# A change to a kernel

A Trainium2 kernel in Tile. Each change is traced through the code before it is run; then its result is given, and at the end why.

## The inputs

From the reference program:

~~~python
D_MODEL = 1024
BATCH = 1
SEQ = 256
DEPTH = 1
HEAD_DIM = 64
N_FOX_HEADS = 8
N_SB_HEADS = 8
FOX_WIDTH = N_FOX_HEADS * HEAD_DIM
SB_WIDTH = N_SB_HEADS * HEAD_DIM
LRU_WIDTH = D_MODEL
LRU_BLOCKS = 16
LRU_BLOCK_DIM = LRU_WIDTH // LRU_BLOCKS
CONV_WIDTH = 4
LRU_C = 8.0
N_BRANCHES = 3
N_EXPERTS = 32
TOP_K = 4
D_EXPERT = D_MODEL
SWIGLU_LIMIT = 7.0
SWIGLU_ALPHA = 1.702
Q_BLOCK = 128
EXPERT_BLOCK = 256
LN_EPS = 1e-5
DEEPNORM_ALPHA = (2.0 * DEPTH) ** 0.25
DEEPNORM_BETA = (8.0 * DEPTH) ** -0.25
IN_SIZES = (FOX_WIDTH, FOX_WIDTH, FOX_WIDTH, N_FOX_HEADS, SB_WIDTH, SB_WIDTH, SB_WIDTH, LRU_WIDTH, LRU_WIDTH)
IN_SPLITS = tuple(sum(IN_SIZES[:i + 1]) for i in range(len(IN_SIZES) - 1))
D_IN = sum(IN_SIZES)
kernel_name = 'hybrid_fox_stickbreak_rglru_moe_deepnorm'
~~~

The reference program's inputs, by name, type and shape:

~~~text
x: float32 [1, 256, 1024]
c: float32 [1, 1024]
w_ada: float32 [1, 1024, 6144]
b_ada: float32 [1, 6144]
ln1_g: float32 [1, 1024]
ln1_b: float32 [1, 1024]
w_in: float32 [1, 1024, 5128]
b_f: float32 [1, 8]
conv_w: float32 [1, 4, 1024]
conv_b: float32 [1, 1024]
lru_wa: float32 [1, 16, 64, 64]
lru_ba: float32 [1, 1024]
lru_wx: float32 [1, 16, 64, 64]
lru_bx: float32 [1, 1024]
lru_lambda: float32 [1, 1024]
w_gate: float32 [1, 1024, 3072]
b_gate: float32 [1, 3072]
w_pa: float32 [1, 512, 1024]
w_pb: float32 [1, 512, 1024]
w_pc: float32 [1, 1024, 1024]
w_o: float32 [1, 1024, 1024]
ln2_g: float32 [1, 1024]
ln2_b: float32 [1, 1024]
w_router: float32 [1, 1024, 32]
b_router: float32 [1, 32]
w_gu: float32 [1, 32, 1024, 2048]
b_gu: float32 [1, 32, 2048]
w_down: float32 [1, 32, 1024, 1024]
b_down: float32 [1, 32, 1024]
~~~

## The kernel

This version passes the check below. Parts that the changes do not touch are left out, as marked.

~~~python
from contextlib import ExitStack
import concourse.bass as bass
import concourse.tile as tile
from concourse import mybir
from concourse.bass import ds
from concourse._compat import with_exitstack
F32 = mybir.dt.float32
F32R = mybir.dt.float32r
I32 = mybir.dt.int32
U32 = mybir.dt.uint32
AF = mybir.ActivationFunctionType
OP = mybir.AluOpType
AX = mybir.AxisListType
PSUM = bass.MemoryType.PSUM
T = 256
D = 1024
NE = 32
CAP = 64
ALPHA = 2.0 ** 0.25
EPS = 1e-5
NEG = -1e30
BIG = 4096.0
RING = 5
GSLOT = 6
GROUP = 4
PAIR = 2
WB = 3
ADA = "00001" "1" "111000" "0000" "00" "1111" "0111" "01110111" "1111111111"
WFAT = 1
ROUND = (0, 2, 3, 1, 5, 7, 4, 6)
UNITS = ((0, 0), (1, 0), (0, 1), (1, 1), (0, 2), (0, 3), (1, 2), (1, 3))
HOME = {"low": (10, 11, 6, 1), "mid": (2, 3, 7, 8, 12, 4), "m1": (17, 18, 14, 15)}
PARTS = ((slice(0, 4),), (slice(0, 4),), (slice(0, 4),), (slice(0, 2), slice(2, 4)))
C_COND, C_S1, C_CW, C_CB, C_BA, C_BX, C_LAM, C_BG, C_BF, C_S2, C_L1 = 0, 8, 24, 56, 64, 72, 80, 88, 112, 113, 129
N_PCOL = 145
K_ID, K_ONE = 0, 128
K_SU, K_SL, K_MASK, K_I32, K_I64, K_II = 0, 128, 256, 512, 544, 608
N_CST, N_CST2 = 256, 672
@with_exitstack
def hybrid_layer_kernel(ctx: ExitStack, tc: tile.TileContext, a: dict, dbg=None):
    nc = tc.nc
    V, S, PE, POOL = nc.vector, nc.scalar, nc.tensor, nc.gpsimd
    def dump(name, ap):
        if dbg is not None and name in dbg:
            nc.sync.dma_start(dbg[name], ap)
    pers = ctx.enter_context(tc.tile_pool(name="pers", bufs=1))
    span = ctx.enter_context(tc.tile_pool(name="span", bufs=1))
    def banks(pool, sizes):
        return lambda tag, name: pool.tile([128, 512], F32, tag=tag, name=name, bufs=sizes[tag])
    def mm(out, lhsT, rhs, start, stop):
        PE.matmul(out, lhsT, rhs, start=start, stop=stop)
    last_load = [None]
    NOSYNC = mybir.DependencyInfo(mybir.DependencyClass.NoSync, mybir.DependencyReason.DATA)
    def after(i, j):
        tc.add_manual_dep(i.ins, j.ins.name, NOSYNC, reason="order")
        return i
    def load(src, name="raw"):
        r = ring.tile([128, 2048], F32, tag="raw", name=name)
        shape = src.shape
        v = r if len(shape) == 2 else r.rearrange("p (a b) -> p a b", a=shape[1])
        last_load[0] = nc.sync.dma_start(v, src)
        return r
    def load_later(out, src):
        after(nc.sync.dma_start(out, src), last_load[0])
    def halves(n, name):
        w = wp.tile([128, 4096], F32R, tag="w", name=name)
        return w[:, :n], w[:, n:2 * n]
    def split(raw, behind=()):
        wh, wl = halves(2048, "w")
        raws = raw if isinstance(raw, list) else [raw]
        w = 2048 // len(raws)
        for n, r in enumerate(raws):
            c = slice(n * w, (n + 1) * w)
            i = S.activation(wh[:, c], r, AF.Copy)
            j = V.tensor_tensor(wl[:, c], r, wh[:, c].bitcast(F32), op=OP.subtract)
            for ins, b in zip((i, j), behind):
                if b is not None:
                    after(ins, b)
        return wh, wl
    def split_to(hi, lo, src):
        return S.activation(hi, src, AF.Copy), V.tensor_tensor(lo, src, hi.bitcast(F32), op=OP.subtract)
    p1 = ExitStack()
    low = p1.enter_context(tc.tile_pool(name="low", bufs=1))
    ring = p1.enter_context(tc.tile_pool(name="ring", bufs=RING))
    mid = p1.enter_context(tc.tile_pool(name="mid", bufs=1))
    wp = p1.enter_context(tc.tile_pool(name="wp", bufs=WB))
    m1 = p1.enter_context(tc.tile_pool(name="m1", bufs=1))
    pools = {"low": low, "mid": mid, "m1": m1}
    home = {i: pools[n] for n, places in HOME.items() for i in places}
    ps1 = p1.enter_context(tc.tile_pool(name="ps1", bufs=1, space=PSUM))
    bank = banks(ps1, {"g": 2, "a": 2, "b": 2, "m": 2})
    def f4(i, name, dt=F32):
        return home.get(i, m1).tile([128, 1024], dt, tag=f"s{i}", name=name)
    def small(shape, name, dt=F32):
        return m1.tile(shape, dt, tag=name, name=name)
# ... lines 96 to 99 left out
    cst = pers.tile([128, N_CST], F32, name="cst")
# ... lines 101 to 103 left out
    cst2 = pers.tile([128, N_CST2 - K_I32], F32, name="cst2")
    ident = cst[:, K_ID:K_ID + 128]
    ones = cst[:, K_ONE:K_ONE + 128]
    SU, SL = tri[:, :128], tri[:, 128:]
    iota32, iota64, II = cst2[:, 0:32], cst2[:, 32:96], cst2[:, 96:160]
    xs = [span.tile([128, D], F32, tag=f"x{t}", name=f"x{t}") for t in range(2)]
# ... lines 110 to 112 left out
    br = pers.tile([128, NE], F32, name="br")
    def col(c, n=1):
        return pcol[:, c:c + n]
    cond = pers.tile([128, 8], F32, name="cond")
    V_t = pers.tile([128, 8], F32, name="cond_t")
# ... lines 118 to 122 left out
    def four(t):
        return t.rearrange("p (f t) -> p f t", f=4)
    def kt(*tiles):
        return lambda k: tiles[k // 4][:, k % 4, :]
    def ada_acc(vec, acc, halves=False):
        for j in range(4):
            raw = load(a["w_ada"][vec, j]).rearrange("p (k c) -> p k c", k=2)
            n = 2 if halves and j == 3 else 1
            for h in range(n):
                c = slice(h * D // n, (h + 1) * D // n)
                for i in range(2):
                    k = 2 * j + i
                    if k == 0:
                        V.tensor_scalar(acc[:, c], raw[:, i, c], cond[:, 0:1], None, op0=OP.mult)
                    else:
                        V.scalar_tensor_tensor(acc[:, c], raw[:, i, c], cond[:, k:k + 1], acc[:, c],
                                               op0=OP.mult, op1=OP.add)
            yield
    def col_sums(acc, p, h):
        mm(p, acc[:, h * 128:(h + 1) * 128], ones[:, 0:1], True, True)
# ... lines 143 to 155 left out
    sh1 = pers.tile([128, 16], F32, name="sh1")
    V.tensor_tensor(sh1[:, 0:8], pada[:, 0:8], col(C_S1, 8), op=OP.add)
    hh = span.tile([128, 8, T], F32R, tag="hh", name="hh")
    hl = span.tile([128, 8, T], F32R, tag="hl", name="hl")
    for b in range(4):
# ... lines 161 to 169 left out
        split_to(hh[:, k:k + 2, :], hl[:, k:k + 2, :], hf)
    hx = (lambda k: hh[:, k, :], lambda k: hl[:, k, :])
    dump("hf", hh.bitcast(F32))
    def bcast(slot, i, name):
        t = f4(slot, name)
        load_later(t, a["bvec"][i:i + 1, :].to_broadcast([128, D]))
        return t
    def ada_row(vec, out, bi, plus, slot, col_out=None):
# ... lines 178 to 180 left out
        for n in range(2):
            p = bank("m", "pa")
            c = slice(512 * n, 512 * n + 512)
            mm(p, ones, acc[:, c], True, True)
            V.scalar_tensor_tensor(out[:, c], p, plus, out[:, c], op0=OP.add, op1=OP.add)
        if col_out is not None:
            p = bank("m", "pac")
            for h in range(8):
# ... lines 189 to 192 left out
    s2c = pers.tile([128, 16], F32, name="s2c")
    def ada_rest():
        rows["g2p"] = span.tile([128, D], F32, tag="g2p", name="g2p")
        yield from ada_row(5, rows["g2p"], 3, 1.0, 0)
        rows["G2"] = f4(16, "G2")
        yield from ada_row(4, rows["G2"], 2, 1.0, GSLOT, s2c[:, 8:16])
        rows["B2"] = f4(0, "B2")
        yield from ada_row(3, rows["B2"], 1, 0.0, 1, s2c[:, 0:8])
        rows["g1p"] = f4(9, "g1p")
        yield from ada_row(2, rows["g1p"], 0, 1.0, 17)
        V.tensor_scalar(rows["g1p"], rows["g1p"], 0.5, None, op0=OP.mult)
        yield
    rest = ada_rest()
    ada_n = [0]
    def ada_step():
        ada_n[0] += 1
        if ADA[ada_n[0]] == "1":
            next(rest, None)
    def proj_T(w, x, nk, p, off):
        wh, wl = (t.rearrange("p (k c) -> p k c", k=nk) for t in w)
        n = 0
        for u, y in ((wh, x[0]), (wh, x[1]), (wl, x[0])):
            for k in range(nk):
                mm(p, u[:, k, off:off + 128], y(k), n == 0, n == 3 * nk - 1)
                n += 1
    def proj_pair(src):
        w = split(load(src))
        p = bank("g", "pp")
        for f in range(2):
            proj_T(w, hx, 8, p[:, f * T:(f + 1) * T], f * 128)
        return p
    def proj_tok(src):
        wh, wl = (t.rearrange("p (k c) -> p k c", k=8) for t in split(load(src)))
        p = bank("g", "pt")
        for t in range(2):
            n = 0
            for x, w in ((hh, wh), (hl, wh), (hh, wl)):
                for k in range(8):
                    mm(p[:, t * 256:(t + 1) * 256], x[:, k, t * 128:(t + 1) * 128], w[:, k, :],
                       n == 0, n == 23)
                    n += 1
        return p
# ... lines 235 to 251 left out
    cl = pers.tile([128, 8], F32, name="cl")
    cm = pers.tile([128, 8], F32, name="cm")
# ... lines 254 to 258 left out
    cp = pers.tile([128, 8], F32, name="cp")
    cn = pers.tile([128, 8], F32, name="cn")
    V.tensor_scalar(cp, cl, 4.0, None, op0=OP.mult)
    V.tensor_scalar(cn, cl, -4.0, None, op0=OP.mult)
    hb = pers.tile([128, 16], F32, name="hb")
    V.tensor_scalar(hb, col(C_BA, 16), 0.5, None, op0=OP.mult)
    hbg = pers.tile([128, 24], F32, name="hbg")
# ... lines 266 to 268 left out
    def fox(h, qa, ka):
        hs = slice(64 * (h % 2), 64 * (h % 2) + 64)
        ft = h // 2
        p = bank("a", "fs")
# ... lines 273 to 280 left out
        st = m1.tile([128, 8], F32, tag="st", name="st", bufs=4)
# ... lines 282 to 294 left out
    def attend(h, w, v, o):
        hs = slice(64 * (h % 2), 64 * (h % 2) + 64)
        c = slice(64 * h, 64 * h + 64)
        mm(o[hs, :T], v[:, 0, c], w[:, :256], True, False)
        mm(o[hs, 128:T], v[:, 1, c], w[:, 256:384], False, True)
    def forget():
        wfh, wfl = (w.rearrange("p (k c) -> p k c", k=8) for w in halves(1024, "wf"))
        rf = ring.tile([128, 8, 128], F32, tag="raw", name="rf")
# ... lines 303 to 319 left out
        FT = small([128, T], "FT")
        V.memset(fe, 1.0)
        V.tensor_tensor_scan(FT, fe, fy, 0.0, OP.mult, OP.add)
        FS = small([128, T], "FS", F32R)
# ... lines 324 to 327 left out
        Fq = pers.tile([128, 2, 8], F32, name="Fq")
# ... lines 329 to 331 left out
        negid = pers.tile([128, 8], F32R, name="negid")
# ... lines 333 to 348 left out
    def stick(h, qb, kb):
        hs = slice(64 * (h % 2), 64 * (h % 2) + 64)
        ft = h // 2
        p = bank("a", "bs")
        mm(p[:, :256], kb[hs, ft, :128], qb[hs, ft, :], True, True)
        mm(p[:, 256:384], kb[hs, ft, 128:], qb[hs, ft, 128:], True, True)
        n = slice(0, 384)
        l = da[:, h % 2, n]
        S.activation(l, p[:, n], AF.Abs)
# ... lines 358 to 407 left out
    for q in range(2):
        r, i, th = (f4(s, n) for s, n in zip(((7, 8, 9), (0, 1, 17))[q], ("r", "i", "th")))
        lru.append((r, i, th))
        for u in range(2):
            pr, pi = bank("a", "pr"), bank("b", "pi")
            for f in range(2):
                ft = 4 * q + 2 * u + f
                p, c = slice(f * T, f * T + T), slice((2 * u + f) * T, (2 * u + f) * T + T)
                mm(pr[:, p], wab[:, ft, :], xv[q][:, c], True, True)
                mm(pi[:, p], wxb[:, ft, :], xv[q][:, c], True, True)
# ... lines 418 to 422 left out
    for q, (r, i, th) in enumerate(lru):
# ... lines 424 to 427 left out
        for f in range(4):
            c = slice(f * T, f * T + T)
            V.tensor_tensor_scan(th[:, c], r[:, c], i[:, c], 0.0, OP.mult, OP.add)
    mg = [four(f4(2 + q, f"merged{q}")) for q in range(2)]
    def merged(f0):
        return mg[f0 // 4][:, f0 % 4:f0 % 4 + 2, :]
    def project(x, src, nk, i):
        nf = 16 // nk
        w = split(load(src[i]))
        for f2 in range(nf // 2):
            p = bank("g", "pm")
            for f in range(2):
                proj_T(w, x, nk, p[:, f * T:(f + 1) * T], (2 * f2 + f) * 128)
            yield i * nf + 2 * f2, p.rearrange("p (f t) -> p f t", f=2)
# ... lines 442 to 451 left out
    for q, (r, i, th) in enumerate(lru):
# ... lines 453 to 455 left out
        split_to(och, ocl, four(th))
        oc.append((och, ocl))
    dump("oc", oc[0][0].bitcast(F32))
    tgu = f4(18, "tgu").rearrange("p (b c) -> p b c", b=2)
    last_tanh = [None]
    def gate_pair(b, i, out):
        p = proj_pair(a["w_gate"][4 * b + i])
        for f in range(2):
            c = 8 * b + 2 * i + f
            last_tanh[0] = after(S.activation(out[:, f, :], p[:, f * T:(f + 1) * T], AF.Tanh, scale=0.5,
                                              bias=hbg[:, c:c + 1]), end_sqrt)
        ada_step()
    for i in range(4):
        t = tgu[:, i % 2].rearrange("p (f t) -> p f t", f=2)
        gate_pair(0, i, t)
        V.scalar_tensor_tensor(merged(2 * i), t, 1.0, merged(2 * i), op0=OP.add, op1=OP.mult)
    def add_branch(b, x, src, nk):
        for q in range(2):
            tg = four(f4(14 + q, "tg4"))
# ... lines 475 to 477 left out
            for i in range(q * nch, (q + 1) * nch):
                for f0, pv in project(x, src, nk, i):
                    u = tgu[:, (f0 // 2) % 2].rearrange("p (f t) -> p f t", f=2)
                    fq = f0 - 4 * q
# ... lines 482 to 496 left out
    gbc = pers.tile([128, 16], F32, name="gbc")
# ... lines 498 to 511 left out
    for b in range(4):
        f = slice(2 * (b % 2), 2 * (b % 2) + 2)
        split_to(mhl[b // 2][0][:, f, :], mhl[b // 2][1][:, f, :], merged(2 * b))
    mx_ = kt(mhl[0][0], mhl[1][0]), kt(mhl[0][1], mhl[1][1])
    stats = [small([128, 4, 6], f"stats{t}") for t in range(2)]
    lg = small([128, 2, NE], "lg")
    mx = pers.tile([128, 2, 8], F32, name="mx")
    ix = pers.tile([128, 2, 8], U32, name="ix")
    ixf = pers.tile([128, 2, 8], F32, name="ixf")
    gt = pers.tile([128, 2, 4], F32, name="gt")
    sm = pers.tile([128, 4], F32, name="sm")
    sel = pers.tile([128, 2, NE], F32, name="sel")
    gate = pers.tile([128, 2, NE], F32, name="gate")
    pos = pers.tile([128, 2, NE], F32, name="pos")
    h2h = span.tile([128, 2, D], F32R, tag="hh", name="h2h")
    h2l = span.tile([128, 2, D], F32R, tag="hl", name="h2l")
    def exp_ln(i):
        return after(S.preload_act_table_set("natural_log_exp_and_others"), i)
    def norm_cols(st, name, table):
        mv = pers.tile([128, 6], F32, name=name)
        V.bn_aggr(mv[:, 0:2], st)
        V.tensor_scalar(mv[:, 1:2], mv[:, 1:2], EPS, None, op0=OP.add)
        after(S.activation(mv[:, 2:3], mv[:, 1:2], AF.Ln), table)
        S.activation(mv[:, 3:4], mv[:, 2:3], AF.Exp, scale=-0.5)
        V.tensor_tensor(mv[:, 4:5], mv[:, 3:4], mv[:, 3:4], op=OP.mult)
        V.scalar_tensor_tensor(mv[:, 4:5], mv[:, 4:5], mv[:, 1:2], mv[:, 3:4], op0=OP.mult, op1=OP.mult)
        V.tensor_scalar(mv[:, 4:5], mv[:, 4:5], -0.5, None, op0=OP.mult)
        V.scalar_tensor_tensor(mv[:, 3:4], mv[:, 3:4], 1.5, mv[:, 4:5], op0=OP.mult, op1=OP.add)
        return mv
# ... lines 541 to 544 left out
    rT = [f4(14 + t, "rT").rearrange("p (k c) -> p k c", k=8) for t in range(2)]
    h2s = [f4((5, 13)[t], "h2") for t in range(2)]
    def unit(t, j):
        if j not in wo:
            wo[j] = [w.rearrange("p (k c) -> p k c", k=8) for w in split(load(a["w_o"][j]))]
        p = bank("g", "py")
        n = 0
        for x, w in ((mx_[0], wo[j][0]), (mx_[1], wo[j][0]), (mx_[0], wo[j][1])):
            for k in range(8):
                mm(p[:, :256], x(k)[:, t * 128:(t + 1) * 128], w[:, k, :], n == 0, n == 23)
                n += 1
        c = slice(256 * j, 256 * j + 256)
        u = small([128, 256], "uo")
        V.tensor_tensor(u, p[:, :256], g1p[:, c], op=OP.mult)
# ... lines 559 to 565 left out
    def route(t):
# ... lines 567 to 576 left out
        oh = m1.tile([128, 4, NE], F32, tag=f"oh{t}", name="oh")
# ... lines 578 to 586 left out
        for n in range(2):
            c = slice(512 * n, 512 * n + 512)
            V.scalar_tensor_tensor(h2s[t][:, c], xs[t][:, c], mv[:, 0:1], G2[:, c], op0=OP.subtract, op1=OP.mult)
        for n in range(2):
            c = slice(512 * n, 512 * n + 512)
            V.scalar_tensor_tensor(h2s[t][:, c], h2s[t][:, c], mv[:, 3:4], B2[:, c], op0=OP.mult, op1=OP.add)
            split_to(h2h[:, t, c], h2l[:, t, c], h2s[t][:, c])
        V.tensor_scalar(sm[:, t:t + 1], mx[:, t, 0:1], -1.0, None, op0=OP.mult)
        ends[:] = [S.activation(gt[:, t, :], mx[:, t, 0:4], AF.Exp, bias=sm[:, t:t + 1], accum_out=sm[:, 2 + t:3 + t])]
        V.reciprocal(sm[:, t:t + 1], sm[:, 2 + t:3 + t])
        V.tensor_scalar(gt[:, t, :], gt[:, t, :], sm[:, t:t + 1], None, op0=OP.mult)
        V.tensor_tensor(oh, oh, gt[:, t, :, None].to_broadcast([128, 4, NE]), op=OP.mult)
        V.tensor_reduce(gate[:, t, :], oh.rearrange("p j e -> p e j"), axis=AX.X, op=OP.add)
    for t, j in UNITS:
        unit(t, j)
        if j == 3:
            route(t)
    dump("gate", gate)
    dump("pos", pos)
    p1.close()
    m2 = ctx.enter_context(tc.tile_pool(name="m2", bufs=1, reuse_waits="tile"))
    ps2 = ctx.enter_context(tc.tile_pool(name="ps2", bufs=1, space=PSUM, reuse_waits="tile"))
    bank = banks(ps2, {"g": 4, "y": 2, "m": 2})
    def flat(tag, name):
        return m2.tile([128, 512], F32, tag=tag, name=name, bufs={"gs": 2, "y": 3}[tag])
    def big(n, name):
        return m2.tile([128, 4 * D], F32, tag=f"b{n}", name=name)
    for n in range(8):
        big(n, "place")
    m2.tile([128, 2, GROUP, CAP], F32R, tag="P", name="place", bufs=2)
    chunk = [0]
    def place_of(name):
        chunk[0] += 1
        return big(ROUND[(chunk[0] - 1) % len(ROUND)], name)
    def load_chunk(src):
        r = place_of("raw")
        nc.sync.dma_start(r, src.rearrange("p r c -> p (r c)"))
        return r
    def gu_chunk(e, q):
        return load_chunk(a["w_gu"][e, q])
    def down_chunk(e, j):
        return load_chunk(a["w_down"][e, j])
    def pair_tile(name):
        return m2.tile([128, 8, 2, CAP], F32, tag="xg", name=name, bufs=3)
    pair_tile("place")
    ahead = {(0, q): gu_chunk(0, q) for q in range(4)}
    bge = m2.tile([128, NE, 16], F32, name="bge")
    g2c = m2.tile([128, 512], F32, name="g2c")
    rows4 = m2.tile([128, D], F32, name="rows4")
    ahead.update({(1, q): gu_chunk(1, q) for q in range(4)})
    nc.sync.dma_start(bge, a["b_gu_f"])
    for i in range(4):
        nc.sync.dma_start(rows4[32 * i:32 * i + 1, :], a["bvec"][4 + i:5 + i, :])
    acc = xs
    def spread(i, n):
        p = bank("m", "prow")
        mm(p, ones[32 * i:32 * i + 1, :], rows4[32 * i:32 * i + 1, n * 512:(n + 1) * 512], True, True)
        return p
    xg = {}
    def columns_on_halves():
        for n in range(2):
            V.tensor_copy(g2c[64 * n:64 * n + 64, :], g2p[64 * n:64 * n + 64, 512 * n:512 * n + 512])
            yield
    def gather(g):
        es = range(g * GROUP, (g + 1) * GROUP)
        P = m2.tile([128, 2, GROUP, CAP], F32R, tag="P", name="P", bufs=2)
        for t in range(2):
            V.tensor_tensor(P[:, t], iota64[:, None, :].to_broadcast([128, GROUP, CAP]),
                            pos[:, t, es[0]:es[0] + GROUP, None].to_broadcast([128, GROUP, CAP]), op=OP.is_equal)
            yield
        pairs = [pair_tile("xg") for _ in range(GROUP // 2)]
        for i, e in enumerate(es):
            xg[e] = (pairs[i // 2], P, i)
        n = GROUP * CAP
        for k in range(8):
            p = bank("m", "pgx")
            c = slice(k * 128, (k + 1) * 128)
            for i, src in enumerate((h2h, h2l)):
                for t in range(2):
                    mm(p[:, :n], src[:, t, c], P[:, t].rearrange("p e s -> p (e s)"), i == t == 0, i == t == 1)
            for i, x in enumerate(pairs):
                S.activation(x[:, k].rearrange("p e s -> p (e s)"), p[:, i * 2 * CAP:(i + 1) * 2 * CAP], AF.Copy)
            yield
    Gs = {}
    def place(e):
        _, P, i = xg[e]
        pgt = m2.tile([128, 2, 2, CAP], F32, tag="pgt", name="pgt", bufs=1)
        for t in range(2):
            V.tensor_scalar(pgt[:, t], P[:, t, i, None, :].bitcast(F32).to_broadcast([128, 2, CAP]),
                            gate[:, t, e:e + 1], None, op0=OP.mult)
        p = bank("m", "pG")
        for t in range(2):
            PE.transpose(p[:, t * 128:(t + 1) * 128], pgt[:, t].rearrange("p h s -> p (h s)"), ident)
        G = m2.tile([128, T], F32, tag="G", name="G", bufs=3)
        S.activation(G, p[:, :T], AF.Copy)
        Gs[e] = G
        yield
    def lo_hi(n):
        return slice(64 * n, 64 * n + 64)
    def up(e, gu, k):
        x, _, i = xg[e]
        if k % 2 == 0 and (e, k // 2) not in ahead:
            ahead[e, k // 2] = gu_chunk(e, k // 2)
        w = ahead[e, k // 2]
        for n in range(2):
            for h in range(2):
                c = (k % 2) * 2 * D + h * D + n * 512
                mm(gu[n][lo_hi(h), :], x[:, k, i % 2, :], w[:, c:c + 512], k == 0, k == 7)
    def evacuate(gu):
        gs = [flat("gs", "gs") for _ in range(2)]
        for n in range(2):
            S.activation(gs[n], gu[n], AF.Copy)
        return gs
    acts = {}
    def swiglu(e, gs):
        act = m2.tile([128, 8, CAP], F32, tag="act", name="act", bufs=2)
        for n in range(2):
            p = bank("m", "pT")
            for f in range(4):
                PE.transpose(p[:, f * 128:(f + 1) * 128], gs[n][:, f * 128:(f + 1) * 128], ident)
            yield
            pv = p.rearrange("p (f i s) -> p i f s", f=4, i=2)
            t = m2.tile([128, 2, 4, CAP], F32, tag="t", name="t", bufs=1)
            for i in range(2):
                b = bge[:, e, 8 * i + 4 * n:8 * i + 4 * n + 4]
                V.tensor_tensor(t[:, i], pv[:, i], b[:, :, None].to_broadcast([128, 4, CAP]), op=OP.add)
            V.tensor_scalar(t[:, 0], t[:, 0], 7.0, None, op0=OP.min)
            sg = m2.tile([128, 4, CAP], F32, tag="sg", name="sg", bufs=2)
            S.activation(sg, t[:, 0], AF.Sigmoid, scale=1.702)
            yield
            V.tensor_scalar(t[:, 1], t[:, 1], 7.0, -7.0, op0=OP.min, op1=OP.max)
            V.scalar_tensor_tensor(t[:, 1], t[:, 1], 1.0, t[:, 0], op0=OP.add, op1=OP.mult)
            yield
            V.tensor_tensor(act[:, 4 * n:4 * n + 4, :], sg, t[:, 1], op=OP.mult)
            acts[e] = act
            yield
    def down(e, f, yp):
        if f % 4 == 0:
            ahead[e, "d"] = down_chunk(e, f // 4)
        w = ahead[e, "d"]
        for n in range(2):
            c = (f % 4) * D + n * 512
            mm(yp[lo_hi(n), :], acts[e][:, f, :], w[:, c:c + 512], f == 0, f == 7)
    def down_out(yp):
        y = flat("y", "y")
        V.tensor_tensor(y, yp, g2c, op=OP.mult)
        return y
    def load_last():
        e, raw = NE - 1, []
        for n in range(2):
            r = place_of("rawl").rearrange("p (f c) -> p f c", f=8)
            for j in range(2):
                for q in PARTS[2 * n + j]:
                    nc.sync.dma_start(r[:, 4 * j + q.start:4 * j + q.stop, :],
                                      a["w_down"][e, j, :, q, n * 512:(n + 1) * 512])
            raw.append(r)
        return raw
    def down_last(pend, raw):
        e = NE - 1
        yp = [bank("m", f"yp{n}") for n in range(2)]
        p = [[bank("g", f"pC{t}") for t in range(2)] for n in range(2)]
        for n in range(2):
            for i, (G, z) in enumerate(pend):
                for t in range(2):
                    mm(p[n][t], G[lo_hi(n), t * 128:(t + 1) * 128], z[lo_hi(n), :], i == 0, False)
        for n in range(2):
            c = slice(n * 512, (n + 1) * 512)
            for f in range(8):
                mm(yp[n][lo_hi(f % 2), :], acts[e][:, f, :], raw[n][:, f, :], f < 2, f > 5)
            y = flat("y", "yl")
            V.tensor_tensor(y, yp[n], g2p[:, c], op=OP.mult)
            for t in range(2):
                mm(p[n][t], Gs[e][:, t * 128:(t + 1) * 128], y, False, True)
            for t in range(2):
                V.tensor_tensor(acc[t][:, c], acc[t][:, c], p[n][t], op=OP.add)
    def combine(pend):
        for t in range(2):
            p = [bank("m", f"pC{n}") for n in range(2)]
            for i, (G, y) in enumerate(pend):
                for n in range(2):
                    mm(p[n], G[lo_hi(n), t * 128:(t + 1) * 128], y[lo_hi(n), :], i == 0, i == len(pend) - 1)
            yield
            for n in range(2):
                c = slice(n * 512, (n + 1) * 512)
                V.tensor_tensor(acc[t][:, c], acc[t][:, c], p[n], op=OP.add)
            yield
    ovf = {}
    def start_moe():
        for n in range(2):
            c = slice(n * 512, (n + 1) * 512)
            for i, (m, op0, op1) in enumerate(((0, OP.subtract, OP.mult), (3, OP.mult, OP.add))):
                p = spread(i, n)
                for t in range(2):
                    V.scalar_tensor_tensor(acc[t][:, c], acc[t][:, c], mvs[t][:, m:m + 1], p, op0=op0, op1=op1)
                yield
        gTs = m2.tile([NE, T], F32, tag="sg", name="gTs", bufs=2)
# ... lines 783 to 787 left out
        for n in range(2):
            c = slice(n * 512, (n + 1) * 512)
            bd = flat("y", "bd")[:NE]
            S.dma_start(bd, a["b_down"][:, c])
# ... lines 792 to 801 left out
        ov = pers.tile([128, NE], F32, name="ov")
        V.tensor_scalar(ov, pn[:, :NE], CAP + 0.5, None, op0=OP.is_gt)
        rk = pers.tile([128, NE], F32, name="rk")
        V.tensor_tensor_scan(rk, ones[:, :NE], ov, 0.0, OP.mult, OP.add)
        n_ov = pers.tile([128, 1], I32, name="n_ov")
# ... lines 807 to 809 left out
        ol = m2.tile([128, 16, NE], F32, tag="P", name="ol", bufs=2)
        lst = pers.tile([128, 16], F32, name="lst")
        lsi = pers.tile([128, 16], I32, name="lsi")
# ... lines 813 to 820 left out
        go = pers.tile([128, 2, NE], F32, name="go")
        V.tensor_scalar(go, pos, CAP - 0.5, None, op0=OP.is_gt)
        V.tensor_tensor(go, go, gate, op=OP.mult)
        ovf.update(n=n_ov, lst=lst, lsi=lsi, go=go)
        yield
    l2 = []
    def second_rows():
        for i in (2, 3):
            row = pair_tile(f"l2{i}").rearrange("p k e s -> p (k e s)")
            for n in range(2):
                S.activation(row[:, n * 512:(n + 1) * 512], spread(i, n), AF.Copy)
                yield
            l2.append(row)
    side = []
    def step(n):
        while n and side:
            if next(side[0], "end") == "end":
                side.pop(0)
            else:
                n -= 1
    def finish():
        step(10 ** 6)
# ... lines 843 to 845 left out
    for e in range(NE + 1):
# ... lines 847 to 854 left out
        gs = evacuate(gu)
        side.append(swiglu(e, gs))
        side.append(place(e))
        if e == 0:
            side.append(columns_on_halves())
            side.append(start_moe())
            continue
        if e % GROUP == GROUP - 2 and e + 2 < NE:
            side.append(gather(e // GROUP + 1))
        if e == NE - 1:
            side.append(second_rows())
            finish()
        yp = bank("y", "yp")
        for f in range(8):
            down(e - 1, f, yp)
            if f % 2:
                step(3)
        if e == NE - 1:
            raw_last = load_last()
        y = down_out(yp)
        pend.append((Gs[e - 1], y))
        if e < NE - 1 and len(pend) == PAIR:
            side.append(combine(pend))
            pend = []
    l2g, l2b = l2
    st2 = pers.tile([128, 2, 2, 6], F32, name="st2")
    mv2 = pers.tile([128, 2, 6], F32, name="mv2")
    zs = big(0, "zs")[:, :2 * D].rearrange("p (t c) -> p t c", t=2)
    zs = [zs[:, t] for t in range(2)]
    def normalize():
# ... lines 885 to 890 left out
        V.tensor_scalar(var, var, EPS, None, op0=OP.add)
        S.activation(root, var, AF.Sqrt)
        V.reciprocal(inv, root)
        V.tensor_tensor(tmp, inv, inv, op=OP.mult)
        V.tensor_tensor(tmp, tmp, var, op=OP.mult)
        V.tensor_scalar(tmp, tmp, -0.5, 1.5, op0=OP.mult, op1=OP.add)
        V.tensor_tensor(inv, inv, tmp, op=OP.mult)
        for t in range(2):
            for n in range(2):
                c = slice(n * 512, (n + 1) * 512)
                V.scalar_tensor_tensor(zs[t][:, c], acc[t][:, c], mv2[:, t, 0:1], l2g[:, c],
                                       op0=OP.subtract, op1=OP.mult)
    normalize()
    n_over = nc.values_load(ovf["n"][0:1, 0:1], min_val=0, max_val=15)
    with tc.For_i(0, n_over) as it:
        e = nc.values_load(ovf["lsi"][0:1, ds(it, 1)], engines=[mybir.EngineType.SP], min_val=0, max_val=NE - 1)
        gsel = m2.tile([128, 2, NE], F32, name="gsel")
        gcol = m2.tile([128, 2], F32, name="gcol")
        ecol = m2.tile([128, 1], F32, name="ecol")
        V.tensor_copy(ecol, ovf["lst"][:, ds(it, 1)])
        for t in range(2):
            V.scalar_tensor_tensor(gsel[:, t, :], iota32, ecol, ovf["go"][:, t, :], op0=OP.is_equal, op1=OP.mult,
                                   accum_out=gcol[:, t:t + 1])
        be = m2.tile([128, 16], F32, name="be")
        nc.sync.dma_start(be, a["b_gu_e"][ds(e, 1)].rearrange("o p f -> (o p) f"))
        hx = big(1, "h2Tf")[:, :2 * D].rearrange("p (k t) -> p k t", k=8)
        for t in range(2):
            h2 = big(2, "h2f")[:, :D]
            V.tensor_tensor(h2, h2h[:, t, :].bitcast(F32), h2l[:, t, :].bitcast(F32), op=OP.add)
            for b in range(2):
                p = bank("m", "phf")
                for k in range(4):
                    PE.transpose(p[:, k * 128:(k + 1) * 128], h2[:, (4 * b + k) * 128:(4 * b + k + 1) * 128], ident)
                S.activation(hx[:, 4 * b:4 * b + 4, t * 128:(t + 1) * 128],
                             p.rearrange("p (k c) -> p k c", k=4), AF.Copy)
        aT = big(3, "aT")[:, :2 * D].rearrange("p (f t) -> p f t", f=8)
        for c in range(4):
            pgu = []
            for i in range(2):
                rv = big(4 + i, "rawf")[:, :2 * D].rearrange("p (k c) -> p k c", k=8)
                for q in range(4):
                    nc.sync.dma_start(rv[:, 2 * q:2 * q + 2, :],
                                      a["w_gu"][ds(e, 1), q, :, :, i * 1024 + c * 256:i * 1024 + c * 256 + 256]
                                      .rearrange("o p r c -> (o p) r c"))
                p = bank("g", "pfg")
                for f in range(2):
                    for k in range(8):
                        mm(p[:, f * T:(f + 1) * T], rv[:, k, f * 128:(f + 1) * 128], hx[:, k, :], k == 0, k == 7)
                pgu.append(p)
            for f in range(2):
                gus = m2.tile([128, 2, T], F32, tag="t", name="fgu", bufs=1)
                g, u = gus[:, 0], gus[:, 1]
                s = m2.tile([128, T], F32, tag="sg", name="fsg", bufs=2)
                ft = 2 * c + f
                V.tensor_scalar(g, pgu[0][:, f * T:(f + 1) * T], be[:, ft:ft + 1], 7.0, op0=OP.add, op1=OP.min)
                V.tensor_scalar(u, pgu[1][:, f * T:(f + 1) * T], be[:, 8 + ft:9 + ft], 7.0, op0=OP.add, op1=OP.min)
                V.tensor_scalar(u, u, -7.0, 1.0, op0=OP.max, op1=OP.add)
                S.activation(s, g, AF.Sigmoid, scale=1.702)
                V.tensor_tensor(g, g, s, op=OP.mult)
                V.tensor_tensor(aT[:, ft, :], g, u, op=OP.mult)
        py = [[bank("g", f"py{t}{n}") for n in range(2)] for t in range(2)]
        for j in range(4):
            rv = big(6 + j % 2, "rawd")[:, :2 * D].rearrange("p (r c) -> p r c", r=2)
            nc.sync.dma_start(rv, a["w_down"][ds(e, 1), j // 2, :, 2 * (j % 2):2 * (j % 2) + 2, :]
                              .rearrange("o p r c -> (o p) r c"))
            for rr in range(2):
                f = 2 * j + rr
                for t in range(2):
                    for n in range(2):
                        mm(py[t][n], aT[:, f, t * 128:(t + 1) * 128],
                           rv[:, rr, n * 512:(n + 1) * 512], f == 0, f == 7)
        for t in range(2):
            for n in range(2):
                c = slice(n * 512, (n + 1) * 512)
                u = flat("gs", "uf")
                V.scalar_tensor_tensor(u, py[t][n], gcol[:, t:t + 1], g2p[:, c], op0=OP.mult, op1=OP.mult)
                V.tensor_tensor(acc[t][:, c], acc[t][:, c], u, op=OP.add)
        normalize()
    dump("acc", acc[0])
    for t in range(2):
        for n in range(2):
            c = slice(n * 512, (n + 1) * 512)
            V.scalar_tensor_tensor(zs[t][:, c], zs[t][:, c], mv2[:, t, 3:4], l2b[:, c], op0=OP.mult, op1=OP.add)
            nc.sync.dma_start(a["out"][t * 128:(t + 1) * 128, c], zs[t][:, c])
def layout(inputs):
    import numpy as np
    g = {k: np.asarray(v) for k, v in inputs.items()}
    f = np.float32
    def blocks(w, cols):
        k, c = w.shape
        return np.ascontiguousarray(w.reshape(k // 128, 128, c // cols, cols).transpose(2, 1, 0, 3)
                                    .reshape(c // cols, 128, (k // 128) * cols))
    def cols(v):
        return v.reshape(-1, 128).T
    def block_diag(w):
        o = np.zeros((128, 8, 128), w.dtype)
        v = w.reshape(8, 2, 64, 64)
        for i in range(2):
            o[64 * i:64 * i + 64, :, 64 * i:64 * i + 64] = v[:, i].transpose(1, 0, 2)
        return o.reshape(128, 1024)
    w_in = g["w_in"][0]
    b_ada = g["b_ada"][0].reshape(6, D)
    pcol = np.zeros((128, N_PCOL), f)
    pcol[:, C_COND:C_COND + 8] = cols(g["c"][0])
    pcol[:, C_S1:C_S1 + 16] = cols(b_ada[0:2])
# ... lines 996 to 1002 left out
    pcol[:, C_L1 + 8:C_L1 + 16] = cols(g["ln1_b"][0])
    wf = np.zeros((D, 128), w_in.dtype)
    for r in (0, 32, 64, 96):
        pcol[r:r + 8, C_BF] = g["b_f"][0]
        wf[:, r:r + 8] = w_in[:, 1536:1544]
    i = np.arange(128)
    cst = np.zeros((128, N_CST), f)
    cst[:, K_ID:K_ID + 128] = np.eye(128)
    cst[:, K_ONE:K_ONE + 128] = 1.0
    cst2 = np.zeros((128, N_CST2), f)
    cst2[:, K_SU:K_SU + 128] = i[:, None] < i[None, :]
    cst2[:, K_SL:K_SL + 128] = i[:, None] > i[None, :]
    cst2[:, K_MASK + 128:K_MASK + 256] = np.where(i[None, :] <= i[:, None], 0.0, NEG)
    cst2[:, K_I32:K_I32 + 32] = np.arange(32)
    cst2[:, K_I64:K_I64 + 64] = np.arange(64)
    cst2[:, K_II:K_II + 64] = np.concatenate([np.eye(64), np.eye(64)])
    return {
        "x": np.ascontiguousarray(g["x"][0]),
        "pcol": pcol,
        "cst": cst,
        "cst2": cst2,
        "wf": blocks(wf, 128)[0],
        "w_router": np.ascontiguousarray(g["w_router"][0].reshape(8, 128, NE).transpose(1, 0, 2)).reshape(128, 256),
        "b_router": np.ascontiguousarray(g["b_router"]),
        "bvec": np.ascontiguousarray(np.concatenate(
            [b_ada[2:6], g["ln1_g"], g["ln1_b"], g["ln2_g"], g["ln2_b"]])),
        "w_ada": np.ascontiguousarray(g["w_ada"][0].reshape(4, 2, 128, 6, D).transpose(3, 0, 2, 1, 4)
                                      .reshape(6, 4, 128, 2 * D)),
        "w_in": blocks(np.concatenate([w_in[:, :1536], w_in[:, 1544:]], axis=1), 256),
        "wab": block_diag(g["lru_wa"][0]),
        "wxb": block_diag(g["lru_wx"][0]),
        "w_gate": blocks(g["w_gate"][0], 256),
        "w_pa": blocks(g["w_pa"][0], 512),
        "w_pb": blocks(g["w_pb"][0], 512),
        "w_pc": blocks(g["w_pc"][0], 256),
        "w_o": blocks(g["w_o"][0], 256),
        "b_gu_f": np.ascontiguousarray(g["b_gu"][0].reshape(NE, 16, 128).transpose(2, 0, 1)),
        "b_gu_e": np.ascontiguousarray(g["b_gu"][0].reshape(NE, 16, 128).transpose(0, 2, 1)),
        "w_gu": np.ascontiguousarray(g["w_gu"][0].reshape(NE, 4, 2, 128, 2 * D).transpose(0, 1, 3, 2, 4)),
        "w_down": np.ascontiguousarray(g["w_down"][0].reshape(NE, 2, 4, 128, D).transpose(0, 1, 3, 2, 4)),
        "b_down": np.ascontiguousarray(g["b_down"][0]),
    }
def kernel(**inputs):
    import numpy as np
    import concourse.bacc as bacc
    from concourse.bass_utils import run_bass_kernel_spmd
    nc = bacc.Bacc("TRN2", target_bir_lowering=False, num_devices=1)
    arrays, args = {}, {}
    for name, v in layout(inputs).items():
        arrays[f"in_{name}_dram"] = v
        args[name] = nc.dram_tensor(f"in_{name}_dram", v.shape, mybir.dt.from_np(v.dtype), kind="ExternalInput").ap()
    args["out"] = nc.dram_tensor("out_0_dram", (T, D), F32, kind="ExternalOutput").ap()
    with tile.TileContext(nc, schedule_with_timeline_sim=True) as tc:
        hybrid_layer_kernel(tc, args)
    r = run_bass_kernel_spmd(nc, [arrays], core_ids=[0])
    return r.results[0]["out_0_dram"].reshape(1, T, D)
~~~

## The check

Each version is built for the chip and then run in the instruction-level simulator with its race detector on. The run must end, and the outputs must be finite and agree with the reference within bounds. A version can fail by a data race, a semaphore race, a deadlock, NaN or inf, wrong values, a read of memory that it has not written, or a refusal by the build. The simulator fills memory that was never written with NaN and refuses most reads of bytes that still belong to an earlier tile. Tile gives a tile its slot at its first write; tiles of one tag take their slots in the order in which the code first writes them, while other ready work may be reordered; a deadlock over slots is found when the kernel is built.

## Change 1, to the kernel above

~~~diff
--- before.py
+++ after.py
@@ -27,10 +27,10 @@
 WB = 3
 ADA = "00001" "1" "111000" "0000" "00" "1111" "0111" "01110111" "1111111111"
 WFAT = 1
-ROUND = (0, 2, 3, 1, 5, 7, 4, 6)
+PLACES = 4
 UNITS = ((0, 0), (1, 0), (0, 1), (1, 1), (0, 2), (0, 3), (1, 2), (1, 3))
-HOME = {"low": (10, 11, 6, 1), "mid": (2, 3, 7, 8, 12, 4), "m1": (17, 18, 14, 15)}
-PARTS = ((slice(0, 4),), (slice(0, 4),), (slice(0, 4),), (slice(0, 2), slice(2, 4)))
+HOME = {"low": (10, 11, 6, 1, 17, 18, 2, 3), "mid": (7, 8, 12, 4), "m1": (14, 15)}
+PARTS = ((slice(0, 4), slice(4, 8)), (slice(0, 4), slice(4, 6), slice(6, 8)))
 C_COND, C_S1, C_CW, C_CB, C_BA, C_BX, C_LAM, C_BG, C_BF, C_S2, C_L1 = 0, 8, 24, 56, 64, 72, 80, 88, 112, 113, 129
 N_PCOL = 145
 K_ID, K_ONE = 0, 128
@@ -610,30 +610,30 @@
     def flat(tag, name):
         return m2.tile([128, 512], F32, tag=tag, name=name, bufs={"gs": 2, "y": 3}[tag])
     def big(n, name):
-        return m2.tile([128, 4 * D], F32, tag=f"b{n}", name=name)
-    for n in range(8):
+        return m2.tile([128, 8 * D], F32, tag=f"b{n}", name=name)
+    for n in range(PLACES):
         big(n, "place")
     m2.tile([128, 2, GROUP, CAP], F32R, tag="P", name="place", bufs=2)
     chunk = [0]
     def place_of(name):
         chunk[0] += 1
-        return big(ROUND[(chunk[0] - 1) % len(ROUND)], name)
+        return big((chunk[0] - 1) % PLACES, name)
     def load_chunk(src):
         r = place_of("raw")
-        nc.sync.dma_start(r, src.rearrange("p r c -> p (r c)"))
+        nc.sync.dma_start(r, src)
         return r
     def gu_chunk(e, q):
         return load_chunk(a["w_gu"][e, q])
-    def down_chunk(e, j):
-        return load_chunk(a["w_down"][e, j])
+    def down_chunk(e):
+        return load_chunk(a["w_down"][e])
     def pair_tile(name):
         return m2.tile([128, 8, 2, CAP], F32, tag="xg", name=name, bufs=3)
     pair_tile("place")
-    ahead = {(0, q): gu_chunk(0, q) for q in range(4)}
+    ahead = {(0, q): gu_chunk(0, q) for q in range(2)}
     bge = m2.tile([128, NE, 16], F32, name="bge")
     g2c = m2.tile([128, 512], F32, name="g2c")
     rows4 = m2.tile([128, D], F32, name="rows4")
-    ahead.update({(1, q): gu_chunk(1, q) for q in range(4)})
+    ahead.update({(1, q): gu_chunk(1, q) for q in range(2)})
     nc.sync.dma_start(bge, a["b_gu_f"])
     for i in range(4):
         nc.sync.dma_start(rows4[32 * i:32 * i + 1, :], a["bvec"][4 + i:5 + i, :])
@@ -685,12 +685,12 @@
         return slice(64 * n, 64 * n + 64)
     def up(e, gu, k):
         x, _, i = xg[e]
-        if k % 2 == 0 and (e, k // 2) not in ahead:
-            ahead[e, k // 2] = gu_chunk(e, k // 2)
-        w = ahead[e, k // 2]
+        if k % 4 == 0 and (e, k // 4) not in ahead:
+            ahead[e, k // 4] = gu_chunk(e, k // 4)
+        w = ahead[e, k // 4]
         for n in range(2):
             for h in range(2):
-                c = (k % 2) * 2 * D + h * D + n * 512
+                c = (k % 4) * 2 * D + h * D + n * 512
                 mm(gu[n][lo_hi(h), :], x[:, k, i % 2, :], w[:, c:c + 512], k == 0, k == 7)
     def evacuate(gu):
         gs = [flat("gs", "gs") for _ in range(2)]
@@ -721,25 +721,23 @@
             acts[e] = act
             yield
     def down(e, f, yp):
-        if f % 4 == 0:
-            ahead[e, "d"] = down_chunk(e, f // 4)
+        if f == 0:
+            ahead[e, "d"] = down_chunk(e)
         w = ahead[e, "d"]
         for n in range(2):
-            c = (f % 4) * D + n * 512
+            c = f * D + n * 512
             mm(yp[lo_hi(n), :], acts[e][:, f, :], w[:, c:c + 512], f == 0, f == 7)
     def down_out(yp):
         y = flat("y", "y")
         V.tensor_tensor(y, yp, g2c, op=OP.mult)
         return y
     def load_last():
-        e, raw = NE - 1, []
-        for n in range(2):
-            r = place_of("rawl").rearrange("p (f c) -> p f c", f=8)
-            for j in range(2):
-                for q in PARTS[2 * n + j]:
-                    nc.sync.dma_start(r[:, 4 * j + q.start:4 * j + q.stop, :],
-                                      a["w_down"][e, j, :, q, n * 512:(n + 1) * 512])
-            raw.append(r)
+        e = NE - 1
+        raw = place_of("rawl").rearrange("p (n f c) -> p n f c", n=2, f=8)
+        for n in range(2):
+            for q in PARTS[n]:
+                nc.sync.dma_start(raw[:, n, q, :],
+                                  a["w_down"][e].rearrange("p (f c) -> p f c", f=8)[:, q, n * 512:(n + 1) * 512])
         return raw
     def down_last(pend, raw):
         e = NE - 1
@@ -752,7 +750,7 @@
         for n in range(2):
             c = slice(n * 512, (n + 1) * 512)
             for f in range(8):
-                mm(yp[n][lo_hi(f % 2), :], acts[e][:, f, :], raw[n][:, f, :], f < 2, f > 5)
+                mm(yp[n][lo_hi(f % 2), :], acts[e][:, f, :], raw[:, n, f, :], f < 2, f > 5)
             y = flat("y", "yl")
             V.tensor_tensor(y, yp[n], g2p[:, c], op=OP.mult)
             for t in range(2):
@@ -914,8 +912,10 @@
         be = m2.tile([128, 16], F32, name="be")
         nc.sync.dma_start(be, a["b_gu_e"][ds(e, 1)].rearrange("o p f -> (o p) f"))
         hx = big(1, "h2Tf")[:, :2 * D].rearrange("p (k t) -> p k t", k=8)
-        for t in range(2):
-            h2 = big(2, "h2f")[:, :D]
+        aTh = big(2, "aTh")
+        aT = aTh[:, :2 * D].rearrange("p (f t) -> p f t", f=8)
+        for t in range(2):
+            h2 = aTh[:, (2 + t) * D:(3 + t) * D]
             V.tensor_tensor(h2, h2h[:, t, :].bitcast(F32), h2l[:, t, :].bitcast(F32), op=OP.add)
             for b in range(2):
                 p = bank("m", "phf")
@@ -923,15 +923,14 @@
                     PE.transpose(p[:, k * 128:(k + 1) * 128], h2[:, (4 * b + k) * 128:(4 * b + k + 1) * 128], ident)
                 S.activation(hx[:, 4 * b:4 * b + 4, t * 128:(t + 1) * 128],
                              p.rearrange("p (k c) -> p k c", k=4), AF.Copy)
-        aT = big(3, "aT")[:, :2 * D].rearrange("p (f t) -> p f t", f=8)
         for c in range(4):
             pgu = []
             for i in range(2):
-                rv = big(4 + i, "rawf")[:, :2 * D].rearrange("p (k c) -> p k c", k=8)
+                rv = big((3, 0)[i], "rawf")[:, :2 * D].rearrange("p (k c) -> p k c", k=8)
                 for q in range(4):
                     nc.sync.dma_start(rv[:, 2 * q:2 * q + 2, :],
-                                      a["w_gu"][ds(e, 1), q, :, :, i * 1024 + c * 256:i * 1024 + c * 256 + 256]
-                                      .rearrange("o p r c -> (o p) r c"))
+                                      a["w_gu"][ds(e, 1), q // 2, :, :].rearrange("o p (r c) -> (o p) r c", r=4)
+                                      [:, 2 * (q % 2):2 * (q % 2) + 2, i * 1024 + c * 256:i * 1024 + c * 256 + 256])
                 p = bank("g", "pfg")
                 for f in range(2):
                     for k in range(8):
@@ -950,9 +949,8 @@
                 V.tensor_tensor(aT[:, ft, :], g, u, op=OP.mult)
         py = [[bank("g", f"py{t}{n}") for n in range(2)] for t in range(2)]
         for j in range(4):
-            rv = big(6 + j % 2, "rawd")[:, :2 * D].rearrange("p (r c) -> p r c", r=2)
-            nc.sync.dma_start(rv, a["w_down"][ds(e, 1), j // 2, :, 2 * (j % 2):2 * (j % 2) + 2, :]
-                              .rearrange("o p r c -> (o p) r c"))
+            rv = big((3, 0)[j % 2], "rawd")[:, :2 * D].rearrange("p (r c) -> p r c", r=2)
+            nc.sync.dma_start(rv, a["w_down"][ds(e, 1)].rearrange("o p (r c) -> (o p) r c", r=8)[:, 2 * j:2 * j + 2, :])
             for rr in range(2):
                 f = 2 * j + rr
                 for t in range(2):
@@ -1038,8 +1036,10 @@
         "w_o": blocks(g["w_o"][0], 256),
         "b_gu_f": np.ascontiguousarray(g["b_gu"][0].reshape(NE, 16, 128).transpose(2, 0, 1)),
         "b_gu_e": np.ascontiguousarray(g["b_gu"][0].reshape(NE, 16, 128).transpose(0, 2, 1)),
-        "w_gu": np.ascontiguousarray(g["w_gu"][0].reshape(NE, 4, 2, 128, 2 * D).transpose(0, 1, 3, 2, 4)),
-        "w_down": np.ascontiguousarray(g["w_down"][0].reshape(NE, 2, 4, 128, D).transpose(0, 1, 3, 2, 4)),
+        "w_gu": np.ascontiguousarray(g["w_gu"][0].reshape(NE, 2, 4, 128, 2 * D).transpose(0, 1, 3, 2, 4)
+                                      .reshape(NE, 2, 128, 8 * D)),
+        "w_down": np.ascontiguousarray(g["w_down"][0].reshape(NE, 8, 128, D).transpose(0, 2, 1, 3)
+                                        .reshape(NE, 128, 8 * D)),
         "b_down": np.ascontiguousarray(g["b_down"][0]),
     }
 def kernel(**inputs):
~~~

### Trace

1. The diff, hunk by hunk.
 - Constants: `ROUND` becomes `PLACES = 4`. `HOME` moves slots 17, 18, 2, 3 into `low`. `PARTS` becomes two tuples of slices.
 - `big`: width `4 * D` becomes `8 * D`; tags b0 to b3 replace b0 to b7; `place_of` cycles through 0, 1, 2, 3.
 - `load_chunk`, `gu_chunk`, `down_chunk` and `ahead`: two chunks per expert for gate/up, one for down.
 - `up`, `down`: new chunk indices and column offsets.
 - `load_last`, `down_last`: one tile viewed `p n f c` in place of two tiles.
 - Overflow loop: `h2` and `aT` share tag b2; `rawf` and `rawd` use `big((3, 0)[...])`; DMA sources are re-viewed.
 - `layout`: new shapes for `w_gu` and `w_down`.

2. Space. Eight tiles of 4096 fp32 are 8 × 16384 = 131072 bytes per partition. Four of 8192 fp32 are 4 × 32768 = 131072. The `m2` total does not move. `HOME` listed 4 + 6 + 4 = 14 slots and lists 8 + 4 + 2 = 14 now, each 4096 bytes, so phase 1 keeps its total too.

3. Does moving a slot between pools break a reader? `f4` looks up `home.get(i, m1)` and keeps the tag `f"s{i}"` with one buffer, so each slot number still has exactly one home. All three pools close at `p1.close()`. The order of uses within a tag is unchanged. Some users are left out (ada_row, qkv, add_branch), but none can see a different tag or buffer count.

4. Weight layout. `w_gu` is reshaped (32, 2, 4, 128, 2048), transposed to (32, 2, 128, 4, 2048), then flattened to 8192 columns. Row block k therefore sits in chunk `k // 4` at `(k % 4) * 2 * D`, and `up` uses exactly these. k=0 reads chunk 0 at column 0; k=5 reads chunk 1 at 2048; k=7, h=1, n=1 reads 6144 + 1024 + 512 = 7680 to 8192, the end of the tile. `w_down` becomes (32, 128, 8, 1024) flattened, and `c = f * D + n * 512` ends at 7168 + 512 + 512 = 8192. Both agree.

5. Chunk rotation. Chunks 0 to 3 are gate/up of experts 0 and 1. At e=1 down(0) takes chunk 4, place 0, whose former holder was read by `up(0)`. At e=2 gate/up take chunks 5 and 6 (places 1, 2) and down(1) chunk 7 (place 3). In general trip e uses 3e−1, 3e and 3e+1. Each chunk's former holder, four earlier, is consumed earlier in code order: chunk 8 (e=3) replaces chunk 4, which down(0) read in trip 1. At e=31 the chunks are 92, 93 and 94, and `load_last` takes 95, place 3. The calls to `up` fall in left-out lines, but an expert's chunks are consumed in the order they are numbered. No circular wait shows here.

6. `load_last`. `raw` has 8192 columns viewed (2, 8, 512). `PARTS[0]` covers f 0–4 and 4–8; `PARTS[1]` covers 0–4, 4–6 and 6–8. All 16 blocks are written, and `down_last` reads `raw[:, n, f, :]`. Sources are [128, q, 512] out of `w_down[e]` viewed with f=8. No unwritten byte is read.

7. Overflow loop, sources. `a["w_gu"][ds(e, 1), q // 2, :, :]` is (1, 128, 8192), viewed [128, 4, 2048]. Rows `2 * (q % 2)` to +2 give global blocks 2q and 2q+1, landing in `rv[:, 2 * q:2 * q + 2, :]`. Correct. `w_down` viewed r=8, rows 2j and 2j+1, is also correct.

8. `aTh`. `aT` has columns 0 to 2048, and `h2` has 2048–3072 for t=0 and 3072–4096 for t=1. These are disjoint. The first write of the tile is `V.tensor_tensor(h2, ...)`, and every element of `aT` is written before the down matmuls. Place 2's former holder is chunk 94, read by down(30). This closes.

9. Place 0 in the overflow loop. Who else holds tag b0? Before the loop stands the unchanged line `zs = big(0, "zs")[:, :2 * D]`. `normalize()` before the loop writes it: `V.scalar_tensor_tensor(zs[t][:, c], acc[t][:, c], ...)`. So zs takes the only buffer of b0, once chunk 92 (place 0, read by `up(31)`) is released. That is legal so far.

10. Is zs finished before the loop takes b0 again? No. Inside the loop, `normalize()` at the end of the body writes zs again. After the loop, `V.scalar_tensor_tensor(zs[t][:, c], zs[t][:, c], mv2[:, t, 3:4], ...)` reads and writes it, and the output DMA reads it. The tile's release must follow all of its accessors, the last of which lies past the loop.

11. Now the new users: `rv = big((3, 0)[i], "rawf")` with i=1 asks for b0 at c=0, and `rawd` with j=1 asks for it too. The first write of `rawf` (the DMA with q=0) needs b0's single slot, hence zs's release. zs's release needs the in-loop `normalize()` and the final output. The in-loop `normalize()` needs `acc`, which needs `py`, then `aT`, then the matmuls over that very `rawf`. The wait closes on itself.

12. Could the earlier numbering have had the same clash? It used 1, 2, 3, 4 + i and 6 + j % 2 inside the loop, so tag b0 was left to zs alone. Halving the number of places forced the loop onto b0 while zs stayed at 0. Does a loop that runs zero trips at run time escape? The body is scheduled at build whatever `n_over` is, so slot allocation meets the cycle anyway.

13. Could the builder instead let `rawf` overwrite zs? A tile gets its slot at first write, after the former tile's release. Nothing printed gives b0 a second buffer: `big` passes no `bufs`, and `m2` has `bufs=1`. Tag b3 has no such fault, since raw_last is read only in `down_last`; b1 has none either, as its last chunk, 93, is read by `up(31)`.

14. Weighing. Weight layout, chunk indices, rotation and space all come out consistent. One fault is certain on every schedule: `rawf` and `rawd` in tag b0 against zs, live across the loop in the same single slot. The forecast is a slot deadlock, found when the kernel is built, before any value is computed.

Verdict before the run: it deadlocks (chance of passing: 4 in 100).

### Result

The version deadlocked.

~~~text
DeadlockException: Deadlock detected!
Tile rawf_7747 (needed by I-7748, InstDMACopy from kernel.py::931) is waiting for a slot of tag 'b0' of pool 'm2' (bufs=1); all of that tag's slots are held by zs_7635.
Tile fgu_7777 (needed by I-7779, InstTensorScalarPtr from kernel.py::944) is waiting for a slot of tag 't' of pool 'm2' (bufs=1); all of that tag's slots are held by fgu_7769.
If the tiles on a line above must be live at the same time, raise bufs= for their tag or give some of them another tag.
  line 1055, in kernel: with tile.TileContext(nc, schedule_with_timeline_sim=True) as tc:
~~~

## Trying a fix

Steps 9 to 12 found this: `rawf_7747`, the i=1 load, waits for tag b0, held by `zs_7635`. Tag t follows: `fgu_7769` needs that load's matmuls and blocks `fgu_7777`. `rawd` repeats the slip. One b3 tile can supply both 2048-column buffers.

~~~diff
--- before.py
+++ after.py
@@ -914,4 +914,5 @@
         hx = big(1, "h2Tf")[:, :2 * D].rearrange("p (k t) -> p k t", k=8)
         aTh = big(2, "aTh")
+        rw = big(3, "rw")
         aT = aTh[:, :2 * D].rearrange("p (f t) -> p f t", f=8)
         for t in range(2):
@@ -927,5 +928,5 @@
             pgu = []
             for i in range(2):
-                rv = big((3, 0)[i], "rawf")[:, :2 * D].rearrange("p (k c) -> p k c", k=8)
+                rv = rw[:, 2 * i * D:2 * (i + 1) * D].rearrange("p (k c) -> p k c", k=8)
                 for q in range(4):
                     nc.sync.dma_start(rv[:, 2 * q:2 * q + 2, :],
@@ -950,5 +951,5 @@
         py = [[bank("g", f"py{t}{n}") for n in range(2)] for t in range(2)]
         for j in range(4):
-            rv = big((3, 0)[j % 2], "rawd")[:, :2 * D].rearrange("p (r c) -> p r c", r=2)
+            rv = rw[:, 2 * (j % 2) * D:2 * (j % 2 + 1) * D].rearrange("p (r c) -> p r c", r=2)
             nc.sync.dma_start(rv, a["w_down"][ds(e, 1)].rearrange("o p (r c) -> (o p) r c", r=8)[:, 2 * j:2 * j + 2, :])
             for rr in range(2):
~~~

Nothing in the loop asks for b0, so `zs` may live through it. `rw` uses columns 0 to 4096 of 8192 in b3, adds no bytes, and its reuse is ordered by tracked reads and writes. The former b3 holder, chunk 95, is likely read before the loop. The remaining risk is a fault elsewhere in the change that the build had not reached, which looks small. Chance of passing: 87 in 100.

The patched version passed the check.

The pass confirms that the cycle over `b0` is gone. It does not show that the check ran the overflow loop, and the patched version was not run on a chip. The patch cures the fault for the check: `rw` keeps two raw buffers, so a load can still overlap matmuls on the other one. It gives up their separate tiles and tags. `rawd` is mended too. The remark on chunk 95 rests on left-out lines.

## Why change 1 failed

The rule comes from the code: `big` gives no `bufs`, and `m2` has `bufs=1`, so each `b` tag holds one live tile. A tile that is first written before a loop and used both inside it and after it keeps its slot through the loop, and a tile first written inside cannot take that slot. Before the change the loop used `big(1)`, `big(2)`, `big(3)`, `big(4 + i)` and `big(6 + j % 2)`, which left `b0` to zs.

On a chip. The build stops while the instructions are being ordered, so no program exists and nothing reaches a chip.

The trace in hindsight. Steps 9 to 11 decided it, and they hold. Step 12 rightly found that the earlier numbering left `b0` to zs alone. It is false where it says that halving the number of places "forced the loop onto b0": the patched version has the same four places, and of the `b` tags the tiles first written inside its loop take only `b1`, `b2` and `b3`.

Step 3 rested partly on left-out users of the slots, and step 5 on left-out `up` calls. The patched version's pass supports the layout, rotation and `load_last` readings of steps 4 to 6, since those lines are unchanged. Whether the check ran the overflow loop, whose sources step 7 reads, is not shown.

To carry over. When a change moves tiles among single-buffer tags, list every tile that is first written before a loop and used inside it or after it, and check that no tile first written inside that loop takes its tag.
